# A change to a kernel

A Trainium2 kernel in raw Bass. Each change is traced through the code before it is run; then its result is given, and at the end why.

## The inputs

From the reference program:

~~~python
D_MODEL = 1024
BATCH = 1
SEQ = 512
DEPTH = 2
GRID_W = 64
CTX_LEN = 256
EPS = 1e-6
ROPE_BASE = 10000.0
CHUNK = 64
GLA_HEADS = 4
GLA_DK = D_MODEL // 16
GLA_DV = D_MODEL // 8
GLA_RANK = 16
GLA_TAU = 16.0
MLSTM_HEADS = 4
MLSTM_DH = D_MODEL // 8
MIX_WIDTH = GLA_HEADS * GLA_DV + MLSTM_HEADS * MLSTM_DH
EVEN_SIZES = (GLA_HEADS * GLA_DK, GLA_HEADS * GLA_DK, GLA_HEADS * GLA_DV, GLA_HEADS * GLA_DV, 2 * GLA_RANK,
              MLSTM_HEADS * MLSTM_DH, MLSTM_HEADS * MLSTM_DH, MLSTM_HEADS * MLSTM_DH, MLSTM_HEADS * MLSTM_DH,
              4 * MLSTM_HEADS)
EVEN_IN = sum(EVEN_SIZES)
NA_HEADS = 16
NA_DH = D_MODEL // NA_HEADS
NA_WIN_H = 8
NA_WIN_W = 16
D_FF = ((8 * D_MODEL // 3 + 255) // 256) * 256
FFN_CONV = 3
kernel_name = 'hybrid_gla_mlstm_natten_convffn_dit'
_drawn_inputs = setup_inputs
def setup_inputs(seed: int = 0) -> dict:
    key = jax.random.key(seed)
    ks = jax.random.split(key, 24)
    n_even = (DEPTH + 1) // 2
    n_odd = DEPTH // 2
    D = D_MODEL
    nrm = lambda k, shape, s: jax.random.normal(k, shape, jnp.float32) * s
    in_gate_b = nrm(ks[12], (n_even, 2, 1, MLSTM_HEADS), 0.1)
    fg_gate_b = jnp.linspace(3.0, 6.0, MLSTM_HEADS, dtype=jnp.float32)[None, None, None, :] + nrm(ks[13], (n_even, 2, 1, MLSTM_HEADS), 0.1)
    return {
        'x': nrm(ks[0], (BATCH, SEQ, D), 1.0),
        'c': nrm(ks[1], (BATCH, D), 1.0),
        'ctx': nrm(ks[2], (BATCH, CTX_LEN, D), 1.0),
        'c_ctx': nrm(ks[3], (D,), 1.0),
        'mod_w': nrm(ks[4], (DEPTH, D, 6 * D), 0.5 * D ** -0.5),
        'mod_b': nrm(ks[5], (DEPTH, 6 * D), 0.02),
        'norm_mix_w': 1.0 + nrm(ks[6], (DEPTH, D), 0.02),
        'norm_ffn_w': 1.0 + nrm(ks[7], (DEPTH, D), 0.02),
        'ev_w_in': nrm(ks[8], (n_even, D, EVEN_IN), D ** -0.5),
        'ev_w_out': nrm(ks[9], (n_even, MIX_WIDTH, D), MIX_WIDTH ** -0.5),
        'gla_a_up': nrm(ks[10], (n_even, 2, GLA_RANK, GLA_HEADS * GLA_DK), GLA_RANK ** -0.5),
        'gla_a_bias': nrm(ks[11], (n_even, 2, GLA_HEADS * GLA_DK), 0.1),
        'gla_norm_w': 1.0 + nrm(ks[14], (n_even, GLA_DV), 0.02),
        'ml_gate_bias': jnp.concatenate([in_gate_b, fg_gate_b], axis=2),
        'ml_norm_w': 1.0 + nrm(ks[15], (n_even, MLSTM_DH), 0.02),
        'na_w_qkv': nrm(ks[16], (n_odd, D, 3 * D), D ** -0.5),
        'na_w_out': nrm(ks[17], (n_odd, D, D), D ** -0.5),
        'na_rpb': nrm(ks[18], (n_odd, NA_HEADS, 2 * NA_WIN_H - 1, 2 * NA_WIN_W - 1), 0.05),
        'ffn_w_up': nrm(ks[19], (DEPTH, D, 2 * D_FF), D ** -0.5),
        'ffn_conv_w': nrm(ks[20], (DEPTH, FFN_CONV, D_FF), FFN_CONV ** -0.5),
        'ffn_conv_b': nrm(ks[21], (DEPTH, D_FF), 0.02),
        'ffn_w_down': nrm(ks[22], (DEPTH, D_FF, D), D_FF ** -0.5),
        'final_norm_w': 1.0 + nrm(ks[23], (D,), 0.02),
    }
def setup_inputs(seed=0):
    import zlib
    import numpy as np
    out = dict(_drawn_inputs(seed))
    spreads = {}
    factors = {'norm_mix_w': 6.264,
     'norm_ffn_w': 6.066,
     'gla_a_bias': 8.0,
     'gla_norm_w': 8.0,
     'ml_norm_w': 63.519,
     'na_rpb': 64.0,
     'ffn_conv_b': 8.0,
     'final_norm_w': 8.293}
    for name, (base, spread) in spreads.items():
        noise = np.random.default_rng([zlib.crc32(name.encode()), seed]).standard_normal(out[name].shape)
        drawn = base * np.exp(spread * noise) if base else spread * noise
        out[name] = __import__('jax').numpy.asarray(drawn.astype(out[name].dtype))
    for name, factor in factors.items():
        out[name] = (out[name] * factor).astype(out[name].dtype)
    return out
~~~

## The kernel

This version passes the check below. Parts that the changes do not touch are left out, as marked.

~~~python
from contextlib import ExitStack, contextmanager
import numpy as np
import concourse.bass as bass
from concourse import mybir
ALU = mybir.AluOpType
ACT = mybir.ActivationFunctionType
AX_X = mybir.AxisListType.X
F32 = mybir.dt.float32
F32R = mybir.dt.float32r
P = 128
D = 1024
KT = D // P
N_CTX, N_LAT = 256, 512
N_TOK = N_CTX + N_LAT
CTX, LAT = slice(0, N_CTX), slice(N_CTX, N_TOK)
TILES = N_TOK // P
# ... lines 17 to 19 left out
GLA_DK, ML_DH = 64, 128
HEADS = 4
# ... lines 22 to 29 left out
FT = D_FF // P
M_GROUP = 4
BLOCK = 1024
RAW_SLOTS, SPLIT_SLOTS = 4, 2
N_IN, N_V, N_OUT, N_UP, N_DOWN, N_QK = 21, 8, 8, 2 * FT, FT, 16
N_FIRST = 5
# ... lines 36 to 53 left out
MOD_TILES = 2 * MOD_PARTS * KT
MOD_FIRST = 2 * KT
S_MIX = MOD_TILES - MOD_FIRST
S_NO_CTX = 8 * KT - MOD_FIRST
assert S_MIX % 4 == 0 and S_UP0 + 40 < S_MIX < S_DOWN0
NEG = -1e30
V_NMIX, V_NFFN, V_NFIN = 0, 16, 32
V_MODB = 40
V_GLAN, V_MLN = V_MODB + MOD_TILES, V_MODB + MOD_TILES + 1
V_ABIAS = V_MLN + 1
V_CONV = V_ABIAS + 4
V_GATEB = V_CONV + 2 * FT * 4
V_CCOL = V_GATEB + 2
V_N = V_CCOL + 2 * KT
def raw_index(s):
    return 2 * s if s < S_MIX else S_MIX + s
# ... lines 70 to 91 left out
        self.sem, self.base, self.k, self.per, self.i = sem, 0, 0, 0, 0
# ... lines 93 to 96 left out
        self.whole, self.base = whole, base
    def at(self, n):
        return self.whole.sem, self.base + n
# ... lines 100 to 102 left out
    def one(self, signal):
        signal.k += 1
        self.newest = signal
        return signal.sem, 1
    def last(self):
        return self.newest.sem, self.newest.count()
# ... lines 109 to 119 left out
def build(nc, xT, start_d, vecs, consts_d, rope_d, reset_d, a_up_d, na_bias_d, c_rows, weights, rows_d, outT):
    ctx = ExitStack()
    with ctx:
        SB0 = 16512
        T = N_TOK * 4
        place = [SB0]
        def at(name, shape, off, dt=F32):
            assert off % 32 == 0
            return nc.alloc_sbuf_tensor_at(name, shape, dt, offset=off)
# ... lines 129 to 142 left out
        ident = take("ident", [P, P])
        ones = take("ones", [P, P])
        vec = take("vec", [P, V_N])
        modm = take("modm", [P, MOD_TILES, 2])
        amod = take("amod", [P, 4, KT, 2])
        epsc = take("epsc", [P, 1])
        rt = take("rt", [P, TILES])
        sc_one = take("sc_one", [P, KT])
# ... lines 151 to 153 left out
        ar = place[0]
        AR_END = 229344
        def norm_buffers(name, off):
            return (at(name + "_sq", [P, 2, N_TOK], off), at(name + "_nt", [P, 2, N_TOK], off + 2 * T),
                    at(name + "_acc", [P, N_TOK], off + 4 * T))
        first_norm = norm_buffers("first_norm", ar)
        later_norm = norm_buffers("later_norm", ar + FT * T)
# ... lines 161 to 166 stand in the diff
        rA = at("rA", [64, N_TOK], ar + 4 * T)
        rB = at("rB", [64, N_TOK], ar + 5 * T)
        rP = at("rP", [64, N_TOK], ar + 6 * T)
        rI = at("rI", [64, N_TOK], ar + 7 * T)
        gt = at("gt", [P, TILES, HEADS, P], ar + 8 * T)
        small = at("small", [P, N_TOK], ar + 8 * T)
        logs = [at(f"logs{i}", [P, N_TOK], ar + x * T) for i, x in enumerate((9, 6, 7))]
        reset = at("reset", [P, 2, N_TOK + 1], ar + 10 * T)
        x0 = ar + 12 * T + 32
# ... lines 176 to 205 left out
        sq = at("sq", [P, HEADS, P], cr + 14336)
# ... lines 207 to 229 left out
        ps = ctx.enter_context(nc.psum_tensor("ps", [P, 8, 512], F32))
        def sem(name):
            return Signal(ctx.enter_context(nc.semaphore(name)))
        vec_loaded, const_loaded, ident_loaded, out_stored, c_loaded = map(
            sem, ("vec_loaded", "const_loaded", "ident_loaded", "out_stored", "c_loaded"))
# ... lines 235 to 244 stand in the diff
        act_own, dve_own, pool_own = map(sem, ("act_own", "dve_own", "pool_own"))
        ones_ready, c_ready, pre_ready = map(sem, ("ones_ready", "c_ready", "pre_ready"))
        norm_root, norm_rt, norm_spread = map(sem, ("norm_root", "norm_rt", "norm_spread"))
        DIRECT = (KT - 1, KT - 1, 4, KT - 1, 4)
        acc_added, sq_ready_n, sq_summed, t_ready, u_hi, u_lo = map(sem, (
            "acc_added", "norm_sq_ready", "norm_sq_summed", "t_ready", "u_hi", "u_lo"))
        class Norm:
            def __init__(self, n, direct):
                self.cx_bank = 7 if n == 3 else 5
                self.sq, self.nt, self.acc = later_norm if n else first_norm
                self.direct = direct
# ... lines 256 to 262 left out
        norm = [Norm(n, direct) for n, direct in enumerate(DIRECT)]
        (in_act_took, in_dve_took, cx_took, xs_used, apre_done, apre_taken, apre_log, cum_ready, v_done, v_act, v_dve,
         rows_done, rows_taken, row_ln, row_args, row_exp, rows_stored, cols_turned, cols_taken,
         dec_exp, dec_ready, state_zero) = map(sem, (
# ... lines 267 to 269 left out
        ga_done, gsc_ready, gkt_done, gktok_ready, gkv_done, gS_ready, gT_ready, gi_done, go_taken = map(sem, (
            "ga_done", "gsc_ready", "gkt_done", "gktok_ready", "gkv_done", "gS_ready", "gT_ready", "gi_done", "go_taken"))
        mC_zero, ml_sc, ml_turned, lw_ready, mD_ready, mqs_ready, msc_ready, mks_ready = map(sem, (
            "mC_zero", "ml_sc", "ml_turned", "lw_ready", "mD_ready", "mqs_ready", "msc_ready", "mks_ready"))
        mC_ready, mh_done, mh_taken = map(sem, ("mC_ready", "mh_done", "mh_taken"))
        rP_loaded = [sem(f"rP_loaded{i}") for i in range(2)]
        rI_loaded = [sem(f"rI_loaded{i}") for i in range(2)]
        sq_ready, sq_added, rms_root, rms_ready, g_scaled, m_scaled = map(sem, (
            "sq_ready", "sq_added", "rms_root", "rms_ready", "g_scaled", "m_scaled"))
        g_turned, g_gated, m_turned, m_gated, u_half, g_hi, g_lo, m_hi, m_lo = map(sem, (
# ... lines 280 to 323 left out
        def tile(i):
            return slice(P * i, P * i + P)
        def halves(t):
            return ((CTX, 1), (LAT, 0))
        def blocks(eng_loop, per, count, body, first=4, last=0):
# ... lines 329 to 351 left out
        def hid_at(k, i, toks, step=8):
            if isinstance(i, int):
                return hid[:, k + step * i, toks]
            return hid[:, bass.ds(i * step + k, 1), toks].rearrange("p a n -> p (a n)")
        def cx_bank(n):
            return ps[:, 2 if n % 2 == 0 else 7, 0:N_CTX]
        def lat_of(layer, g, mm):
            bank = 3 + mm if g == 0 else (0, 1, 3, 4)[mm] if layer == 0 else (0, 1, 2, 7)[mm]
            return ps[:, bank, :]
        def ctx_of(mm):
            return ps[:, (2, 7)[mm // 2], 256 * (mm % 2):256 * (mm % 2) + 256]
        block = ctx.enter_context(nc.Block())
# ... lines 364 to 369 stand in the diff
                    sp.wait_ge(used.sem, least + 4 * i)
                src = weights[r] if isinstance(i, int) else \
                    weights[bass.ds(i * turn + r, 1), :, :].rearrange("a p n -> (a p) n")
                sp.dma_start(raw[:, r % 4, :], src).then_inc(raw_loaded[r % 4].sem, 16)
            def run(a, b, used, least):
                turns = (b - a) // 4
                if turns > 1:
                    with sp.Fori(0, turns) as i:
                        for n in range(4):
                            load(a + n, i, used, least + n)
                    a, least = a + 4 * turns, least + 4 * turns
                for n in range(b - a):
                    load(a + n, 0, used, least + n)
            def load_scale(k):
# ... lines 384 to 409 stand in the diff
            sp.dma_start(reset[:, :, :], reset_d).then_inc(const_loaded.sem, 16)
# ... lines 411 to 426 stand in the diff
                sp.dma_start(outT[:, k, :], fout[:, k, :]).then_inc(out_stored.sem, 16)
            sp.wait_ge(out_stored.sem, 16 * KT)
        @block.gpsimd
        def _(pool):
            own = Own(pool)
            pool.memset(ones[:, :], 1.0).then_inc(*own.one(ones_ready))
            pool.memset(epsc[:, :], EPS).then_inc(*own.one(ones_ready))
            def low(s, i):
                pool.wait_ge(*own.last())
                pool.wait_ge(hi_ready.sem, s_count(s, i))
                pool.tensor_tensor(wsp[:, s % 2, 1, :], raw[:, raw_index(s) % 4, :],
# ... lines 438 to 445 stand in the diff
            pool.wait_ge(xs_used.sem, 12)
            pool.wait_ge(*own.last())
            pool.memset(mC[:, :, :, :], 0.0).then_inc(*own.one(mC_zero))
            def weigh(un):
                (n, z, i), b = UNITS[un], un % 2
# ... lines 451 to 453 left out
                pool.tensor_tensor(mD[:, b, :, :], mD[:, b, :, :],
                                   cmask[:, 2 + z, :].unsqueeze(1).to_broadcast([P, HEADS, P]), ALU.add)\
# ... lines 456 to 481 left out
        def _(act):
            own = Own(act)
            def high(s, i=0):
# ... lines 485 to 492 left out
                act.activation(wsp[:, s % 2, 0, :], raw[:, raw_s % 4, :], ACT.Copy).then_inc(*own.one(hi_ready))
            act.wait_ge(vec_loaded.sem, 16)
            act.activation(vec[:, V_CCOL:V_CCOL + 2 * KT], vec[:, V_CCOL:V_CCOL + 2 * KT], ACT.Silu)\
# ... lines 496 to 498 left out
            def square(q, k, toks, updated):
                act.wait_ge(*own.last())
                act.wait_ge(*updated)
                if 3 <= k and k - 2 < q.direct:
                    act.wait_ge(*q.acc_added.at(k - 2))
                elif k >= 3:
# ... lines 505 to 525 stand in the diff
                for k in range(KT):
                    act.wait_ge(*q.t_ready.at(k + 1))
                    act.wait_ge(*own.last())
                    if toks != LAT:
                        act.activation(u[:, k, 0, CTX], q.nt[:, k % 2, CTX], ACT.Identity, bias=B(k, 1))\
                           .then_inc(*own.one(act_own))
                    dst, src = u[:, k, 0, LAT], q.nt[:, k % 2, LAT]
                    if permute:
                        act.activation(src, src, ACT.Identity, bias=B(k, 0)).then_inc(*own.one(act_own))
                        act.wait_ge(*own.last())
                        act.activation(dst.rearrange("p (g r c) -> p r g c", g=8, c=8),
                                       src.rearrange("p (r g c) -> p r g c", g=8, c=8), ACT.Copy)\
                           .then_inc(*own.one(q.hi_ready.whole))
                    else:
                        act.activation(dst, src, ACT.Identity, bias=B(k, 0)).then_inc(*own.one(q.hi_ready.whole))
            def out_projection(s0, q, f, toks):
                for m in range(N_OUT):
                    act.wait_ge(block_used.sem, s0 + m + 1)
                    high(s0 + m + 2)
                    if m:
                        square(q, m - 1, toks, (f.out_updated.sem, m))
                square(q, KT - 1, toks, (f.out_updated.sem, KT))
            def shift(layer, part):
                return lambda k, r: modm[:, (layer * MOD_PARTS + part) * KT + k, r:r + 1]
# ... lines 550 to 561 stand in the diff
            def log_sigmoid_parts(parts, rows, out_signal):
                act.wait_ge(*own.last())
                for src, to in parts:
                    act.activation(to[0:rows, :], src, ACT.Abs).then_inc(*own.one(act_own))
                act.wait_ge(*own.last())
                for src, to in parts:
                    act.activation(to[0:rows, :], to[0:rows, :], ACT.Exp, scale=-1.0).then_inc(*own.one(act_own))
                act.wait_ge(*own.last())
                for src, to in parts:
                    act.activation(to[0:rows, :], to[0:rows, :], ACT.Ln, bias=1.0).then_inc(*own.one(out_signal))
            def decay_taken(zp):
                b = 3 + 2 * (zp % 2)
                act.wait_ge(apre_done.sem, zp + 1)
                for t, bank, w in ((LAT, b, N_LAT), (CTX, b + 1, N_CTX)):
                    act.wait_ge(*own.last())
                    act.activation(cum[:, zp, t], ps[:, bank, 0:w], ACT.Identity,
                                   bias=vec[:, V_ABIAS + zp:V_ABIAS + zp + 1]).then_inc(*own.one(apre_taken))
# ... lines 579 to 582 left out
            def rows_evict():
                act.wait_ge(rows_done.sem, 2)
                for row, b, col in ((rA, 3, 0), (rB, 5, 1)):
                    for t, bank, w in ((LAT, b, N_LAT), (CTX, b + 1, N_CTX)):
                        act.wait_ge(*own.last())
                        act.activation(row[:, t], ps[0:64, bank, 0:w], ACT.Identity,
                                       bias=vec[0:64, V_GATEB + col:V_GATEB + col + 1]).then_inc(*own.one(rows_taken))
            def decay_exps(zp):
                act.wait_ge(cum_ready.sem, zp + 1)
                act.wait_ge(*own.last())
                act.activation(qd[:, zp, :], cum[:, zp, :], ACT.Exp, scale=1.0 / GLA_TAU).then_inc(*own.one(act_own))
                act.activation(kd[:, zp, :], cum[:, zp, :], ACT.Exp, scale=-1.0 / GLA_TAU).then_inc(*own.one(act_own))
# ... lines 595 to 600 left out
            def row_exps():
# ... lines 602 to 605 left out
                act.activation(rB[:, :], rB[:, :], ACT.Exp, scale=-1.0).then_inc(*own.one(row_exp))
# ... lines 607 to 652 left out
            for b in range(N_V):
# ... lines 654 to 668 left out
                for i in range(0, TILES, 2):
                    act.wait_ge(v_done.sem, TILES * cg + i + 1)
                    act.wait_ge(*own.last())
                    out, src = (dst[:, i, :], ps[:, i, :]) if cg == 0 else \
# ... lines 673 to 676 left out
            def states_decayed(s, c):
# ... lines 678 to 681 left out
                for z in range(2):
                    for p in range(GLA_PAIRS):
                        act.activation(gS[:, z, c, p, :], gT[:, z, p, :], ACT.Copy,
                                       scale=gdec[:, 2 * z + p, before(s, z, c):before(s, z, c) + 1])\
# ... lines 686 to 716 left out
            def squared(which, i):
                src = (gt, ml_t)[which]
# ... lines 719 to 730 left out
            def scaled(which, i, turn):
# ... lines 732 to 734 left out
                for hd in range(HEADS):
                    act.activation(dst[:, i, hd, :], dst[:, i, hd, :], ACT.Copy,
                                   scale=rms[:, stat(which, i), hd:hd + 1])\
# ... lines 738 to 794 left out
            def feed_forward(q, layer, s_up, s_down, toks):
                lo, w = (0, CW) if layer == 0 else (L0C, N_LAT)
                cv = V_CONV + layer * FT * 4
                def up(n, i):
                    j, par = n // 2, (n // 2) % 2
                    if n % 2 == 0:
# ... lines 801 to 815 left out
                        act.activation(conv[:, par, lo:lo + w], apad[:, par, lo + 1:lo + 1 + w], ACT.Identity,
                                       bias=c(3), scale=c(1)).then_inc(*own.one(q.c_ready))
# ... lines 818 to 898 left out
            for p in range(N_NA + 4):
# ... lines 900 to 916 left out
                if p >= 7 and p % 4 == 3:
                    m = (p - 7) // 4
                    act.wait_ge(o_done.sem, 2 * m + 2)
                    for n, (out, hi, lo) in enumerate(tokens_of(m)):
                        act.activation(hi, out, ACT.Copy).then_inc(*own.one(y_hi if n else act_own))
# ... lines 922 to 926 left out
        def _(dve):
            own = Own(dve)
            def modulate(m, i, cols=2):
# ... lines 930 to 934 left out
                for col in range(cols - 1, -1, -1):
                    out = modm[:, m, col:col + 1] if isinstance(i, int) else \
                        modm[:, bass.ds(i * 4 + m, 1), col:col + 1].rearrange("p a b -> p (a b)")
                    dve.scalar_tensor_tensor(out=raw[:, r % 4, :] if col == 0 else left[:, :], in0=raw[:, r % 4, :],
                                             scalar=1.0, in1=c[:, col, :], op0=ALU.mult, op1=ALU.mult,
                                             accum_out=out).then_inc(*own.one(mod_done if col == 0 else pre_ready))
            def take_mod(a, b):
                dve.wait_ge(*own.last())
                bias = vec[:, V_MODB + a:V_MODB + b].unsqueeze(2).to_broadcast([P, b - a, 2])
                dve.tensor_tensor(modm[:, a:b, :], modm[:, a:b, :], bias, ALU.add).then_inc(*own.one(dve_own))
            def norm_scale(idx):
# ... lines 946 to 948 left out
                w = vec[:, w0:w0 + KT].unsqueeze(2).to_broadcast([P, KT, 2])
                dve.wait_ge(*own.last())
                dve.scalar_tensor_tensor(out=amod[:, idx, :, :], in0=modm[:, sc:sc + KT, :], scalar=1.0, in1=w,
                                         op0=ALU.add, op1=ALU.mult).then_inc(*own.one(dve_own))
            def add_squares(q, k, toks):
                dve.wait_ge(*q.sq_ready.at(k + 1))
                dve.wait_ge(*own.last())
                dve.tensor_tensor(q.acc[:, toks], q.acc[:, toks], q.sq[:, k % 2, toks], ALU.add)\
                   .then_inc(*own.one(q.acc_added.whole))
            def normalise(q, idx, B, toks, permute=False):
                first = toks.start // P
# ... lines 960 to 966 stand in the diff
                    for k in range(KT):
                        dve.wait_ge(*own.last())
                        dve.scalar_tensor_tensor(out=fout[:, k, :], in0=h[:, k, LAT],
                                                 scalar=vec[:, V_NFIN + k:V_NFIN + k + 1], in1=spread[0],
                                                 op0=ALU.mult, op1=ALU.mult).then_inc(*own.one(q.t_ready.whole))
                    return
                for k in range(KT + 1):
                    if k < KT:
                        dve.wait_ge(*own.last())
                        for t, r in parts:
                            dve.scalar_tensor_tensor(out=q.nt[:, k % 2, t], in0=h[:, k, t],
                                                     scalar=amod[:, idx, k, r:r + 1], in1=spread[r],
                                                     op0=ALU.mult, op1=ALU.mult)\
                               .then_inc(*own.one(q.t_ready.whole if r == 0 else dve_own))
                    if k >= 1:
                        e = k - 1
                        dve.wait_ge(*q.hi_ready.at(e + 1))
                        dve.wait_ge(*own.last())
                        for t, r in parts:
                            src, hi, dst = q.nt[:, e % 2, t], u[:, e, 0, t].bitcast(F32), u[:, e, 1, t]
                            if permute and r == 0:
                                grid = lambda x: x.rearrange("p (g r c) -> p r g c", g=8, c=8)
                                dve.tensor_tensor(grid(dst), src.rearrange("p (r g c) -> p r g c", g=8, c=8),
                                                  grid(hi), ALU.subtract).then_inc(*own.one(q.lo_ready.whole))
                            else:
                                dve.scalar_tensor_tensor(out=dst, in0=src, scalar=B(e, r), in1=hi, op0=ALU.add,
                                                         op1=ALU.subtract)\
                                   .then_inc(*own.one(q.lo_ready.whole if r == 0 else dve_own))
            def shift(layer, part):
                return lambda k, r: modm[:, (layer * MOD_PARTS + part) * KT + k, r:r + 1]
            def scale_of(k):
                dve.wait_ge(sc_loaded[k].sem, 16)
                dve.wait_ge(*own.last())
                for col in (1, 0):
                    dve.scalar_tensor_tensor(out=start_w[:, 0, k, :] if col == 0 else left[:, :],
                                             in0=start_w[:, 0, k, :], scalar=1.0, in1=c_both[:, col, :],
                                             op0=ALU.mult, op1=ALU.mult, accum_out=modm[:, KT + k, col:col + 1])\
                       .then_inc(*own.one(mod_done if col == 0 else pre_ready))
                dve.wait_ge(*own.last())
                dve.scalar_tensor_tensor(out=amod[:, 0, k, :], in0=modm[:, KT + k, :], scalar=sc_one[:, k:k + 1],
# ... lines 1007 to 1030 stand in the diff
                        dve.wait_ge(*own.last())
                        for t, r in ((CTX, 1), (LAT, 0)):
                            dve.scalar_tensor_tensor(out=u[:, e, 1, t], in0=q.nt[:, e % 2, t], scalar=B(e, r),
                                                     in1=u[:, e, 0, t].bitcast(F32), op0=ALU.add, op1=ALU.subtract)\
                               .then_inc(*own.one(q.lo_ready.whole if r == 0 else dve_own))
            dve.memset(modm[:, :, :], 0.0).then_inc(*own.one(dve_own))
            dve.wait_ge(vec_loaded.sem, 16)
            dve.tensor_scalar(sc_one[:, :], vec[:, V_MODB + KT:V_MODB + 2 * KT], 1.0, None, ALU.add)\
               .then_inc(*own.one(dve_own))
# ... lines 1040 to 1049 left out
            def running_sum(zp):
# ... lines 1051 to 1053 left out
                dve.scalar_tensor_tensor(out=log[:, :], in0=cum[:, zp, :], scalar=0.0, in1=log[:, :],
                                         op0=ALU.min, op1=ALU.subtract).then_inc(*own.one(dve_own))
# ... lines 1056 to 1059 left out
                else:
                    dve.tensor_tensor_scan(cum[:, zp, ::-1], reset[:, 0, N_TOK:0:-1], log[:, ::-1], 0.0,
                                           ALU.mult, ALU.add).then_inc(*own.one(cum_ready))
            def turned(n):
# ... lines 1064 to 1068 left out
                dve.scalar_tensor_tensor(out=dst, in0=ps[:, n % 2, :], scalar=q_scale(n), in1=rope[:, cos, :],
                                         op0=ALU.mult, op1=ALU.mult).then_inc(*own.one(in_dve_took))
                dve.wait_ge(*own.last())
                dve.scalar_tensor_tensor(out=xs[:, :], in0=xs[:, :], scalar=q_scale(n), in1=rope[:, sin, :],
                                         op0=ALU.mult, op1=ALU.mult).then_inc(*own.one(dve_own))
# ... lines 1074 to 1146 left out
            for b in range(N_V):
# ... lines 1148 to 1165 left out
                for i in range(1, TILES, 2):
                    dve.wait_ge(v_done.sem, TILES * cg + i + 1)
                    dve.wait_ge(*own.last())
                    out, src = (dst[:, i, :], ps[:, i, :]) if cg == 0 else \
# ... lines 1170 to 1225 left out
            def numerators(un):
# ... lines 1227 to 1242 left out
                for hd in range(HEADS):
                    dst, src, w = ml_t[:, i, hd, :], out(hd, 0, ML_DH), mden[:, hd // 2, hd % 2:hd % 2 + 1]
# ... lines 1245 to 1454 left out
            dve.memset(nab[:, :, :, 0:N_CTX], 0.0).then_inc(*own.one(nab_zero))
# ... lines 1456 to 1460 left out
            for p in range(N_NA + 4):
                if p < N_NA:
                    j = p % NA_TILES
                    dve.wait_ge(bias_loaded[j].sem, 16 * (p // NA_TILES + 1))
                    for e in range(2 * p, 2 * p + 2):
# ... lines 1466 to 1469 left out
                        dve.tensor_tensor_reduce(out=nas[:, x, :], in0=ps[:, 2 * (p % 2) + par, :], in1=nab[:, j, par, :],
                                                 scale=-1.0, scalar=-NEG, op0=ALU.add, op1=ALU.min,
                                                 accum_out=nast[:, x, 0:1]).then_inc(*own.one(s_biased))
                if 1 <= p <= N_NA:
                    x = 2 * (p - 1) % NA_SLOTS
                    dve.wait_ge(p_exp.sem, 2 * p)
                    dve.reciprocal(nast[:, x:x + 2, 2], nast[:, x:x + 2, 1]).then_inc(*own.one(dve_own))
# ... lines 1477 to 1480 left out
                if p >= 7 and p % 4 == 3:
                    m = (p - 7) // 4
                    dve.wait_ge(y_hi.sem, m + 1)
                    for n, (out, hi, lo) in enumerate(tokens_of(m)):
                        dve.tensor_tensor(lo, out, hi.bitcast(F32), ALU.subtract).then_inc(*own.one(y_lo if n else dve_own))
            add_out(ffn[1], S_OUT1, 1, LAT)
            normalise(norm[3], 3, shift(1, 3), LAT)
            feed_forward(ffn[1], 1, S_UP1, S_DOWN1, LAT)
            normalise(norm[4], None, None, LAT)
# ... lines 1490 to 1496 stand in the diff
                    pe.wait_ge(*q.sq_ready.at(k + 1))
                    if k == q.direct - 1:
                        src = q.acc
                        if k:
                            pe.wait_ge(*q.acc_added.at(k))
                    else:
                        src = q.sq[:, k % 2, :]
                    for i in range(first, TILES):
                        mm = pe.matmul(ps[:, q.cx_bank, 2 * i:2 * i + 2], src[:, tile(i)], ones[:, 0:2],
# ... lines 1506 to 1516 stand in the diff
                for k in range(KT):
                    if ready is not None:
                        pe.wait_ge(*ready.at(k + 1))
                    for a, (wp, xp) in enumerate(PASSES):
                        w = wsp[:, s % 2, wp, tile(k)]
                        first, last = k == 0 and a == 0, k == KT - 1 and a == 2
                        if cx is not None:
                            pe.matmul(cx, w, x[:, k, xp, CTX], start=first, stop=last)
                        mm = pe.matmul(lat, w, x[:, k, xp, toks], start=first, stop=last)
                mm.then_inc(*own.one(block_used))
            def tokens(s, b, taken, done):
# ... lines 1528 to 1536 left out
                                           start=(k == 0 and a == 0), stop=(k == KT - 1 and a == 2),
                                           skip_group_check=True)
                        if k == KT - 1:
                            mm.then_inc(*own.one(done))
                if b < 3:
                    mm.then_inc(*own.one(block_used))
# ... lines 1543 to 1558 stand in the diff
                for o in range(2):
                    mm = pe.matmul(ps[0:2, 3 + o, :], vec[:, V_CCOL + 2 * k:V_CCOL + 2 * k + 2],
# ... lines 1561 to 1577 stand in the diff
                if k == 0:
                    pe.wait_ge(lo_ready.sem, s + 1)
                    if n >= 2:
                        pe.wait_ge(in_act_took.sem, n - 1)
                    if 3 <= n <= 14:
                        pe.wait_ge(in_dve_took.sem, n - 2)
                for a, (wp, xp) in enumerate(PASSES):
                    first, last = k == 0 and a == 0, k == KT - 1 and a == 2
                    mm = pe.matmul(ps[:, n % 2, :], wsp[:, s % 2, wp, tile(k)], u[:, k, xp, LAT], start=first, stop=last,
# ... lines 1587 to 1613 left out
            def first_part(n, k):
                if k == 0:
                    pe.wait_ge(lo_ready.sem, n + 1)
                if n == 0:
                    pe.wait_ge(*norm[0].lo_ready.at(k + 1))
                for a, (wp, xp) in enumerate(PASSES):
                    first, last, w = k == 0 and a == 0, k == KT - 1 and a == 2, wsp[:, n, wp, tile(k)]
# ... lines 1621 to 1649 left out
            for cg in range(2):
                first = lambda i: [(in_act_took, N_FIRST), (in_dve_took, N_FIRST - 1), (rows_taken, 4), (cx_took, N_FIRST)]
# ... lines 1652 to 1707 left out
            def columns(kind):
                pe.wait_ge(row_exp.sem, 3)
                src = (rW, rA, rB)[kind]
# ... lines 1711 to 1779 left out
            def out_first(m, ks):
                s = S_OUT0 + m
                pe.wait_ge(lo_ready.sem, s + 1)
                for k in ks:
                    for a, (wp, xp) in enumerate(PASSES):
                        w = wsp[:, s % 2, wp, tile(k)]
                        first, last = k == 0 and a == 0, k == KT - 1 and a == 2
# ... lines 1787 to 1842 left out
            def feed_forward(q, n, layer, s_up, s_down, toks):
# ... lines 1844 to 1850 left out
                def down_part(b, kk, mm_, lat, cx):
                    g, first = b // (FT // 2), b % (FT // 2) == 0 and kk == 0
# ... lines 1853 to 1863 left out
                def down(b):
                    g, first = b // (FT // 2), b % (FT // 2) == 0
# ... lines 1866 to 1905 left out
            for cg in range(2):
                first = lambda i: [(qk_taken, N_QK)]
# ... lines 1908 to 1928 left out
            def turn(p):
# ... lines 1930 to 2012 left out
def kernel(**inputs):
# ... lines 2014 to 2020 left out
    at = np.concatenate([[0], np.cumsum(sizes)])
# ... lines 2022 to 2031 left out
    def up(w):
        a, b = column_blocks(w[:, :D_FF]), column_blocks(w[:, D_FF:])
        return np.stack([a, b], axis=1).reshape(2 * FT, P, BLOCK)
    qkv = g["na_w_qkv"][0]
    stream += [up(g["ffn_w_up"][0]), row_blocks(g["ffn_w_down"][0])]
    stream += [column_blocks(qkv[:, :2 * D]), row_blocks(qkv[:, 2 * D:]), column_blocks(g["na_w_out"][0])]
    stream += [up(g["ffn_w_up"][1]), row_blocks(g["ffn_w_down"][1])]
    stream = np.concatenate(stream, axis=0)
    mods = np.concatenate([g["mod_w"][l].T.reshape(-1, P, D) for l in range(2)], axis=0)
# ... lines 2041 to 2047 stand in the diff
        vecs[:, V_NMIX + KT * l:V_NMIX + KT * l + KT] = by_part(g["norm_mix_w"][l])
        vecs[:, V_NFFN + KT * l:V_NFFN + KT * l + KT] = by_part(g["norm_ffn_w"][l])
        vecs[:, V_MODB + 48 * l:V_MODB + 48 * l + 48] = by_part(g["mod_b"][l])
        cv = np.stack([by_part(g["ffn_conv_w"][l, t]) for t in range(3)] + [by_part(g["ffn_conv_b"][l])], axis=2)
        vecs[:, V_CONV + 4 * FT * l:V_CONV + 4 * FT * l + 4 * FT] = cv.reshape(P, 4 * FT)
    vecs[:, V_NFIN:V_NFIN + KT] = by_part(g["final_norm_w"])
    vecs[:, V_GLAN] = g["gla_norm_w"][0]
    vecs[:, V_MLN] = g["ml_norm_w"][0]
    vecs[:, V_ABIAS:V_ABIAS + 4] = by_part(g["gla_a_bias"][0].reshape(-1))
# ... lines 2057 to 2077 left out
~~~

## The check

Each version is built for the chip and then run in the instruction-level simulator with its race detector on. The run must end, and the outputs must be finite and agree with the reference within bounds. A version can fail by a data race, a semaphore race, a deadlock, NaN or inf, wrong values, a read of memory that it has not written, or a refusal by the build. The simulator fills memory that was never written with NaN and refuses most reads of bytes that still belong to an earlier tile.

## Change 1, to the kernel above

~~~diff
--- before.py
+++ after.py
@@ -161,6 +161,7 @@
         fout = at("fout", [P, KT, N_LAT], ar + 5 * T)
         shrow = at("shrow", [P, D], ar + 5 * T)
         start_w = at("start_w", [P, 2, KT, BLOCK], ar + 5 * T + 4096)
+        start_s = at("start_s", [P, KT, 512], ar + 5 * T + 4096 + 4 * BLOCK * 4)
         mqk = at("mqk", [P, 8, N_TOK], ar)
         cum = at("cum", [P, 4, N_TOK], ar)
         rW = at("rW", [64, N_TOK], ar + 3 * T)
@@ -235,10 +236,11 @@
         x_again = [sem(f"x_again{i}") for i in range(2)]
         raw_loaded = [sem(f"raw_loaded{i}") for i in range(RAW_SLOTS)]
         x_loaded = [sem(f"x_loaded{i}") for i in range(4)]
-        sc_loaded = [sem(f"sc_loaded{i}") for i in range(KT)]
+        sc_loaded = [sem(f"sc_loaded{i}") for i in range(6)]
         sh_loaded = [sem(f"sh_loaded{i}") for i in range(KT // 2)]
         ccol_ready, sh_done, shrow_ready, sh_turned, sh_ready = map(sem, (
             "ccol_ready", "sh_done", "shrow_ready", "sh_turned", "sh_ready"))
+        sc_done, scrow_ready, sc_turned = map(sem, ("sc_done", "scrow_ready", "sc_turned"))
         bias_loaded = [sem(f"bias_loaded{i}") for i in range(NA_TILES)]
         hi_ready, lo_ready, block_used = map(sem, ("hi_ready", "lo_ready", "block_used"))
         mod_done = sem("mod_done")
@@ -364,6 +366,7 @@
         @block.sync
         def _(sp):
             sp.dma_start(vec[:, :], vecs).then_inc(vec_loaded.sem, 16)
+            sp.dma_start(ident[:, :], consts_d[:, 0:P]).then_inc(ident_loaded.sem, 16)
             sp.dma_start(c_both[:, :, :], c_rows).then_inc(c_loaded.sem, 16)
             def load(r, i, used, least, turn=4):
                 if used is not None:
@@ -384,26 +387,32 @@
                 sp.dma_start(start_w[:, 0, k, :], start_d[:, 0, k, :]).then_inc(sc_loaded[k].sem, 16)
             def load_x(j):
                 sp.dma_start(h[:, 2 * j:2 * j + 2, :], xT[:, 2 * j:2 * j + 2, :]).then_inc(x_loaded[j].sem, 16)
+            def load_shift(j):
+                sp.dma_start(start_w[:, 1, 2 * j:2 * j + 2, :], start_d[:, 1, 2 * j:2 * j + 2, :])\
+                  .then_inc(sh_loaded[j].sem, 16)
+            def load_scales(j):
+                sp.dma_start(start_w[:, 0, 4 + 2 * j:6 + 2 * j, :], start_d[:, 0, 4 + 2 * j:6 + 2 * j, :])\
+                  .then_inc(sc_loaded[4 + j].sem, 16)
             load_scale(0)
+            load_shift(0)
             load_scale(1)
             load_x(0)
             load_x(1)
             load_scale(2)
             load_x(2)
             load_x(3)
+            load_shift(1)
             load_scale(3)
-            for j in range(KT // 2):
-                sp.dma_start(start_w[:, 1, 2 * j:2 * j + 2, :], start_d[:, 1, 2 * j:2 * j + 2, :])\
-                  .then_inc(sh_loaded[j].sem, 16)
+            load_shift(2)
+            load_shift(3)
+            load_scales(0)
             load(raw_index(0), 0, None, 0)
-            sp.dma_start(ident[:, :], consts_d[:, 0:P]).then_inc(ident_loaded.sem, 16)
+            load_scales(1)
             load(raw_index(1), 0, None, 0)
-            for k in range(4, KT):
-                load_scale(k)
             for s in range(2):
                 load(raw_index(s) + 1, 0, None, 0)
-            sp.wait_ge(mod_done.sem, KT)
-            sp.wait_ge(sh_turned.sem, 1)
+            sp.wait_ge(mod_done.sem, HEADS)
+            sp.wait_ge(sc_turned.sem, 1)
             sp.dma_start(rope[:, :, :], rope_d).then_inc(const_loaded.sem, 16)
             sp.dma_start(sel[:, :, :], consts_d[:, P:2 * P].rearrange("p (a b) -> p a b", a=2)).then_inc(const_loaded.sem, 16)
             sp.dma_start(cmask[:, :, :], consts_d[:, 2 * P:6 * P].rearrange("p (a b) -> p a b", a=4)).then_inc(const_loaded.sem, 16)
@@ -411,16 +420,16 @@
             sp.dma_start(aup[:, :, :], a_up_d).then_inc(const_loaded.sem, 16)
             for s in range(2, 4):
                 load(raw_index(s), 0, lo_ready, s - 1)
-                load(raw_index(s) + 1, 0, mod_done, KT + s - 1)
+                load(raw_index(s) + 1, 0, mod_done, HEADS + s - 1)
             with sp.Fori(0, (S_MIX - 4) // 4) as i:
                 for s in range(4, 8):
                     load(raw_index(s), i, lo_ready, s - 1, turn=8)
-                    load(raw_index(s) + 1, i, mod_done, KT + s - 1, turn=8)
+                    load(raw_index(s) + 1, i, mod_done, HEADS + s - 1, turn=8)
             for s in range(S_MIX, S_MIX + 4):
                 if s % 2 == 0:
                     load(raw_index(s), 0, lo_ready, S_MIX - 1 + (s - S_MIX) // 2)
                 else:
-                    load(raw_index(s), 0, mod_done, S_MIX + KT - 1 + (s - S_MIX) // 2)
+                    load(raw_index(s), 0, mod_done, S_MIX + HEADS - 1 + (s - S_MIX) // 2)
             run(raw_index(S_MIX + 4), raw_index(S_END), lo_ready, S_MIX + 1)
             for k in range(KT):
                 sp.wait_ge(*norm[4].t_ready.at(k + 1))
@@ -438,8 +447,8 @@
                                    wsp[:, s % 2, 0, :].bitcast(F32), ALU.subtract).then_inc(*own.one(lo_ready))
             low(0, 0)
             low(1, 0)
-            pool.wait_ge(mod_done.sem, KT)
-            pool.wait_ge(sh_turned.sem, 1)
+            pool.wait_ge(mod_done.sem, HEADS)
+            pool.wait_ge(sc_turned.sem, 1)
             pool.memset(mv[:, :, :, ML_DH:ML_DH + 1], 1.0).then_inc(*own.one(ones_ready))
             for s in range(2, s_feat(P2_FIRST) + 2):
                 low(s, 0)
@@ -505,21 +514,15 @@
                     act.wait_ge(*q.sq_summed.at(k - q.direct))
                 dst = q.sq[:, k % 2, toks] if k else q.acc[:, toks]
                 act.activation(dst, h[:, k, toks], ACT.Square).then_inc(*own.one(q.sq_ready.whole))
-            def roots_of_all(q):
-                act.wait_ge(ones_ready.sem, 2)
-                act.wait_ge(*q.sq_summed.at(KT - q.direct + 1))
-                act.wait_ge(*own.last())
-                act.activation(q.acc[:, LAT], ps[:, 6, :], ACT.Sqrt, bias=epsc[:, 0:1], scale=1.0 / D)\
-                   .then_inc(*own.one(act_own))
-                act.activation(q.acc[:, CTX], ps[:, q.cx_bank, 0:N_CTX], ACT.Sqrt, bias=epsc[:, 0:1], scale=1.0 / D)\
-                   .then_inc(*own.one(norm_root))
-            def normalise(q, B, toks, permute=False):
+            def root(q, toks):
                 first = toks.start // P
                 act.wait_ge(ones_ready.sem, 2)
                 act.wait_ge(*q.sq_summed.at(KT - q.direct + 1))
                 act.wait_ge(*own.last())
                 act.activation(rt[:, first:], ps[:, q.cx_bank, 2 * first:2 * TILES:2], ACT.Sqrt, bias=epsc[:, 0:1],
                                scale=1.0 / D).then_inc(*own.one(norm_root))
+            def normalise(q, B, toks, permute=False):
+                root(q, toks)
                 if B is not None:
                     high_parts(q, B, toks, permute)
             def high_parts(q, B, toks, permute=False):
@@ -550,12 +553,15 @@
             all_tokens = slice(0, N_TOK)
             for k in range(KT):
                 square(norm[0], k, all_tokens, (x_loaded[k // 2].sem, 16))
-            roots_of_all(norm[0])
+            root(norm[0], all_tokens)
             high(0)
             act.wait_ge(sh_done.sem, 1)
             act.wait_ge(*own.last())
             act.activation(shrow[0:2, 0:512], ps[0:2, 3, :], ACT.Copy).then_inc(*own.one(act_own))
             act.activation(shrow[0:2, 512:1024], ps[0:2, 4, :], ACT.Copy).then_inc(*own.one(shrow_ready))
+            act.wait_ge(sc_done.sem, 1)
+            act.wait_ge(sh_turned.sem, 1)
+            act.activation(shrow[0:2, 0:512], ps[0:2, 7, :], ACT.Copy).then_inc(*own.one(scrow_ready))
             high(1)
             act.wait_ge(sh_ready.sem, 1)
             high_parts(norm[0], shift(0, 0), all_tokens)
@@ -960,7 +966,7 @@
                 dve.wait_ge(norm_root.sem, q.turn)
                 dve.wait_ge(*own.last())
                 dve.reciprocal(rt[:, first:], rt[:, first:]).then_inc(*own.one(norm_rt))
-                dve.wait_ge(norm_spread.sem, q.turn - 1)
+                dve.wait_ge(norm_spread.sem, q.turn)
                 spread = {0: ps[:, 6, :], 1: ps[:, q.cx_bank, 0:N_CTX]}
                 parts = ((CTX, 1), (LAT, 0)) if toks != LAT else ((LAT, 0),)
                 if idx is None:
@@ -1007,24 +1013,33 @@
                                          in1=vec[:, V_NMIX + k:V_NMIX + k + 1].to_broadcast([P, 2]),
                                          op0=ALU.add, op1=ALU.mult).then_inc(*own.one(dve_own))
             def first_operand(q, B):
+                spread = {0: ps[:, 6, :], 1: ps[:, q.cx_bank, 0:N_CTX]}
                 dve.wait_ge(norm_root.sem, q.turn)
                 dve.wait_ge(*own.last())
-                dve.reciprocal(q.acc[:, :], q.acc[:, :]).then_inc(*own.one(norm_rt))
+                dve.reciprocal(rt[:, :], rt[:, :]).then_inc(*own.one(norm_rt))
+                dve.wait_ge(norm_spread.sem, q.turn)
                 for k in range(KT + 1):
                     if k < KT:
                         dve.wait_ge(*own.last())
                         for t, r in ((CTX, 1), (LAT, 0)):
                             dve.scalar_tensor_tensor(out=q.nt[:, k % 2, t], in0=h[:, k, t],
-                                                     scalar=amod[:, 0, k, r:r + 1], in1=q.acc[:, t],
+                                                     scalar=amod[:, 0, k, r:r + 1], in1=spread[r],
                                                      op0=ALU.mult, op1=ALU.mult)\
                                .then_inc(*own.one(q.t_ready.whole if r == 0 else dve_own))
+                    if k == 2:
+                        dve.wait_ge(sc_turned.sem, 1)
+                        dve.tensor_tensor(modm[:, KT + 4:2 * KT, :], ps[:, 4, 0:8].rearrange("p (k r) -> p k r", r=2),
+                                          sc_one[:, 4:KT].unsqueeze(2).to_broadcast([P, 4, 2]), ALU.add)\
+                           .then_inc(*own.one(dve_own))
+                        dve.wait_ge(*own.last())
+                        dve.tensor_tensor(amod[:, 0, 4:KT, :], modm[:, KT + 4:2 * KT, :],
+                                          vec[:, V_NMIX + 4:V_NMIX + KT].unsqueeze(2).to_broadcast([P, 4, 2]), ALU.mult)\
+                           .then_inc(*own.one(dve_own))
                     if k == 1:
                         dve.wait_ge(sh_turned.sem, 1)
                         dve.tensor_tensor(modm[:, 0:KT, :], ps[:, 3, 0:2 * KT].rearrange("p (k r) -> p k r", r=2),
                                           vec[:, V_MODB:V_MODB + KT].unsqueeze(2).to_broadcast([P, KT, 2]), ALU.add)\
                            .then_inc(*own.one(sh_ready))
-                    if 1 <= k <= 4:
-                        scale_of(k + 3)
                     if k >= 1:
                         e = k - 1
                         dve.wait_ge(*q.hi_ready.at(e + 1))
@@ -1490,7 +1505,7 @@
         @block.tensor
         def _(pe):
             own = Own(pe)
-            def normalise(q, toks):
+            def sums(q, toks):
                 first = toks.start // P
                 pe.wait_ge(ones_ready.sem, 2)
                 for k in range(q.direct - 1, KT):
@@ -1506,11 +1521,16 @@
                                        start=(k == q.direct - 1 and i == first), stop=(k == KT - 1),
                                        skip_group_check=True)
                     mm.then_inc(*own.one(q.sq_summed.whole))
+            def spread(q, toks):
+                first = toks.start // P
                 pe.wait_ge(norm_rt.sem, q.turn)
                 for i in range(first, TILES):
                     out = ps[:, q.cx_bank, tile(i)] if i < N_CTX // P else ps[:, 6, tile(i - N_CTX // P)]
                     mm = pe.matmul(out, rt[:, i:i + 1].to_broadcast([P, P]), ident[:, :], start=True, stop=True)
                 mm.then_inc(*own.one(norm_spread))
+            def normalise(q, toks):
+                sums(q, toks)
+                spread(q, toks)
             PASSES = ((0, 0), (0, 1), (1, 0))
             def features(s, i, lat, cx, x, ready=None, toks=LAT):
                 pe.wait_ge(lo_ready.sem, s_count(s, i))
@@ -1543,16 +1563,6 @@
                 else:
                     pe.wait_ge(done.sem, done.count())
                     pe.nop().then_inc(*own.one(block_used))
-            def sums_of_all(q):
-                pe.wait_ge(ones_ready.sem, 2)
-                for k in (KT - 2, KT - 1):
-                    pe.wait_ge(*q.sq_ready.at(k + 1))
-                    if k == KT - 2:
-                        pe.wait_ge(*q.acc_added.at(k))
-                    src = q.acc if k == KT - 2 else q.sq[:, k % 2, :]
-                    for t, out in ((LAT, ps[:, 6, :]), (CTX, ps[:, q.cx_bank, 0:N_CTX])):
-                        mm = pe.matmul(out, ones[:, :], src[:, t], start=(k == KT - 2), stop=(k == KT - 1))
-                    mm.then_inc(*own.one(q.sq_summed.whole))
             def shift_part(k):
                 if k % 2 == 0:
                     pe.wait_ge(sh_loaded[k // 2].sem, 16)
@@ -1561,17 +1571,35 @@
                                    start_w[:, 1, k, 512 * o:512 * o + 512], start=(k == 0), stop=(k == KT - 1))
                 if k == KT - 1:
                     mm.then_inc(*own.one(sh_done))
+            def scale_part(k):
+                if k % 4 == 0:
+                    pe.wait_ge(sc_loaded[4 + k // 4].sem, 16)
+                mm = pe.matmul(ps[0:2, 7, :], vec[:, V_CCOL + 2 * k:V_CCOL + 2 * k + 2], start_s[:, k, :],
+                               start=(k == 0), stop=(k == KT - 1))
+                if k == KT - 1:
+                    mm.then_inc(*own.one(sc_done))
             pe.wait_ge(ccol_ready.sem, 1)
-            for k in range(2):
+            for k in range(4):
                 shift_part(k)
-            sums_of_all(norm[0])
-            for k in range(2, KT):
-                shift_part(k)
+            sums(norm[0], slice(0, N_TOK))
+            shift_part(4)
+            shift_part(5)
             pe.wait_ge(ident_loaded.sem, 16)
+            spread(norm[0], slice(0, N_TOK))
+            shift_part(6)
+            shift_part(7)
+            for k in range(4):
+                scale_part(k)
             pe.wait_ge(shrow_ready.sem, 1)
             for k in range(KT):
                 mm = pe.transpose(ps[:, 3, 2 * k:2 * k + 2], shrow[0:2, tile(k)], ident[0:2, 0:2])
             mm.then_inc(*own.one(sh_turned))
+            for k in range(4, KT):
+                scale_part(k)
+            pe.wait_ge(scrow_ready.sem, 1)
+            for k in range(4):
+                mm = pe.transpose(ps[:, 4, 2 * k:2 * k + 2], shrow[0:2, tile(k)], ident[0:2, 0:2])
+            mm.then_inc(*own.one(sc_turned))
             def project(q):
                 n, k = q // KT, q % KT
                 s = s_feat(n)
@@ -2041,7 +2069,9 @@
     mixed = np.stack([stream[:S_MIX], mods[MOD_FIRST:]], axis=1).reshape(-1, P, BLOCK)
     weights = np.concatenate([mixed, stream[S_MIX:]], axis=0)
     shifts = g["mod_w"][0][:, :D].reshape(KT, P, D)
-    start = np.stack([mods[KT:2 * KT], shifts]).transpose(2, 0, 1, 3)
+    scales = g["mod_w"][0][:, D + 512:2 * D].reshape(KT, P, 512).transpose(1, 0, 2).reshape(P, 4, D)
+    scales = np.concatenate([mods[KT:KT + 4].transpose(1, 0, 2), scales], axis=1)
+    start = np.stack([scales, shifts.transpose(1, 0, 2)], axis=1)
     by_part = lambda v: v.reshape(-1, P).T
     vecs = np.zeros((P, V_N), np.float32)
     for l in range(2):
~~~

### Trace

1. The hunks, in order.
- `start_s` [P, 8, 512] fp32 at `ar + 5T + 4096 + 16384`, inside `start_w`.
- `sc_loaded` shrinks to 6; new `sc_done`, `scrow_ready`, `sc_turned`.
- SP: `ident` load moved up; `load_shift`, `load_scales` added; loads reordered; the waits become `mod_done >= HEADS` and `sc_turned >= 1`; later `mod_done` thresholds drop from KT to HEADS.
- Pool: the same two waits change before the `mv` memset.
- ACT: `roots_of_all` removed, `root` split out; a new copy of bank 7 into `shrow[0:2, 0:512]`.
- DVE: `normalise` waits `norm_spread >= q.turn`; `first_operand` uses `rt` and banks 6 and 5; a new `k == 2` block reads bank 4; `scale_of(4..7)` removed.
- PE: `normalise` split into `sums` and `spread`; `sums_of_all` removed; `scale_part` writes bank 7; four transposes write bank 4.
- Host: `start[:, 0]` holds four row tiles, then the packed scale columns.

2. Layout of `start_s`. One `start_w[:, 0, k, :]` row is 1024 × 4 = 4096 B, so the offset 16384 is `start_w[:, 0, 4, :]`. `start_s` spans 8 × 512 × 4 = 16384 B, exactly rows 4..7, and nothing grows. The host array [P, 8, 512] reshaped to [P, 4, 1024] puts contraction tiles 2j and 2j+1 in row 4+j. Columns `D+512:2D` are scale tiles 4..7. The values match `start_s[:, k, :]`.

3. Who writes `start_s`? `load_scales(0)` writes rows 4:6, which is k = 0..3, on `sc_loaded[4]`. `load_scales(1)` writes rows 6:8, which is k = 4..7, on `sc_loaded[5]`. `scale_part(0)` waits `sc_loaded[4] >= 16` and `scale_part(4)` waits `sc_loaded[5] >= 16`, so both reads follow their DMA. The bytes are written under the name `start_w`, never under `start_s`. Both are fixed-offset tensors made by `at`; whether the simulator accepts that read is not settled by a printed line, and it stays an open risk.

4. Removed waits. `scale_of(4..7)` carried `sc_loaded[k]` waits and four `mod_done` increments. The printed removal covers k = 4..7, so the first scales now give 4 increments (the calls for 0..3 are in lines left out). Thresholds `HEADS + s - 1` shift by the same 4: for s = 2 the value 9 becomes 5, still the first `modulate`. `sums_of_all` waited `ones_ready`, `sq_ready(7)`, `acc_added(6)`, `sq_ready(8)`; `sums` with direct = 7 runs k = 6, 7 and makes the same waits. It gives two `sq_summed` increments, and `root` waits `KT - 7 + 1 = 2`. `norm_spread` now gains one increment for norm 0, which agrees with `q.turn` replacing `q.turn - 1`.

5. Bank 5. `sums` writes columns 0..11, with `start` only at k = 6, i = 0; the other columns find cleared bits and overwrite, and k = 7 adds. ACT reads it after `sq_summed`. `spread` overwrites it after `norm_rt`, which follows `norm_root`. `ident_loaded` is waited just before `spread`. DVE reads banks 5 and 6 after `norm_spread >= 1`, one PSUM input per instruction. Meanwhile PE writes banks 3, 4 and 7, so no bank is shared there.

6. Bank 7 and `shrow`. PE's group of eight matmuls ends with `sc_done`. ACT waits `sc_done` and `sh_turned` before overwriting `shrow[0:2, 0:512]`. The PSUM page of the Trainium skill states that matmuls complete in program order, so `sh_turned` on the last transpose covers all eight reads. ACT's earlier write of those bytes is covered through `shrow_ready`, then `sh_turned`. Bank 4 was read by ACT before `shrow_ready`, which PE waits before both sets of transposes. These close.

7. Deadlock? PE order: shifts 0..3, `sums`, shifts 4..5, `spread` (needs `norm_rt`), shifts 6..7, scales 0..3, eight transposes, scales 4..7, four transposes. ACT order: squares, `root`, `high(0)`, `sh_done`, `sc_done`, `high(1)`, `sh_ready`, `high_parts`. DVE gives `norm_rt` at the head of `first_operand`, `sh_ready` at k = 1, and waits `sc_turned` at k = 2. ACT's `scrow_ready` precedes `high_parts` and needs only PE. `high(1)` needs a raw load issued before SP's first wait. No cycle appears in the printed lines.

8. The `k == 2` block on DVE. The trip begins with `dve.wait_ge(*own.last())`, then two `scalar_tensor_tensor` writes of `q.nt[:, 0]`. ACT's read of that slot at k = 0 is covered by `hi_ready.at(1)`, waited at trip 1. Then `sc_turned`, and `modm[:, 12:16, :] = ps[:, 4, 0:8] + sc_one[:, 4:8]`. `sc_one` already holds bias + 1, so `amod = modm * w` equals the old `(modm + sc_one) * w`. The memset of `modm` lies behind several `own.last()` waits. The second instruction has its own wait, and `amod[:, 0, 4]` is first read at trip 4 behind another. Do later readers see the changed `modm[:, 12:16]`? Only `amod[:, 0]` used it in the printed lines.

9. Who reuses bank 4 after DVE's new read? `apre` and `rows` use banks 3..6, and they consume a product of `u`. PE waits `norm[0].lo_ready.at(k + 1)` in `first_part`; `lo_ready.at(2)` is incremented in trip 2 after the block, behind `own.last()`. Any matmul that needs all eight k is therefore later. The output banks of `first_part` are in lines left out. `cx_bank(n)` gives banks 2 and 7 for the context half; n = 1 would write bank 7, which follows `scrow_ready` in PE order, so ACT's read is finished.

10. Do `first_part` outputs touch banks 5 and 6 while DVE still reads them? In the old code DVE read `q.acc`, and banks 5 and 6 were free after `norm_root`. DVE now reads them through trip 7. The printed `project` writes `ps[:, n % 2, :]`, banks 0 and 1, and `cx_bank` gives 2 and 7. `rows_evict` and `decay_taken` take banks 3..6 from products that come after `u`. The matmul lines of `first_part` are left out, so no conflict is shown.

11. Arena reuse. SP loads `rope`, `reset` and others after `mod_done >= 4` and `sc_turned >= 1`. `reset` sits at `ar + 10T` = 30720, inside `start_w`, which runs from 19456 to 84992. Readers of `start_w`: `scale_of(0..3)`, whose column-0 instruction is the last access and raises `mod_done`; the shift and scale matmuls, all before `sc_turned` on PE. The DMA writes into it were each waited by those readers: `sc_loaded[0..3]` on DVE, the rest on PE. Pool's memset of `mv` has the same pair of waits. The old `mod_done >= 8` also implied DVE had reached trip 4; the norm buffers span 0..5T = 15360, and `x0` = 12T + 32 lies above them. The placements of `rope`, `sel`, `cmask`, `aup`, `mv` are left out.

12. Operands. `scale_part` uses fp32 [128, 2] against [128, 512], one bank, two partitions. The transposes take [2, 128] fp32 into two columns each, without accumulation. The broadcast inputs start at partition 0.

13. Weighing. No printed line shows an unordered access, a cycle or a wrong value. The riskiest new access is the reload of the arena over `start_s`, closed by `sp.wait_ge(sc_turned.sem, 1)`. The read through the alias `start_s` and the longer life of banks 5 and 6 remain the open risks. The forecast is a pass.

Verdict before the run: it passes the check (chance of passing: 66 in 100).

### Result

The version read memory that it had not written, or went out of bounds.

~~~text
RuntimeError: Attempt to read data for sbuf tensor start_s_74 (id: 31) accessed memory that's potentially conflicting with
  - start_w_73 (line 128, 
~~~

## Trying a fix

Step 3 found it: the refused read names `start_s_74` (id 31), in `scale_part`, and the bytes belong to `start_w_73`, which both `load_scales` calls write. The message is cut after "line 128". Reading through `start_w` supplies one owner and leaves the loads alone.

~~~diff
--- before.py
+++ after.py
@@ -162,5 +162,4 @@
         shrow = at("shrow", [P, D], ar + 5 * T)
         start_w = at("start_w", [P, 2, KT, BLOCK], ar + 5 * T + 4096)
-        start_s = at("start_s", [P, KT, 512], ar + 5 * T + 4096 + 4 * BLOCK * 4)
         mqk = at("mqk", [P, 8, N_TOK], ar)
         cum = at("cum", [P, 4, N_TOK], ar)
@@ -1575,5 +1574,6 @@
                 if k % 4 == 0:
                     pe.wait_ge(sc_loaded[4 + k // 4].sem, 16)
-                mm = pe.matmul(ps[0:2, 7, :], vec[:, V_CCOL + 2 * k:V_CCOL + 2 * k + 2], start_s[:, k, :],
+                mm = pe.matmul(ps[0:2, 7, :], vec[:, V_CCOL + 2 * k:V_CCOL + 2 * k + 2],
+                               start_w[:, 0, 4 + k // 2, 512 * (k % 2):512 * (k % 2) + 512],
                                start=(k == 0), stop=(k == KT - 1))
                 if k == KT - 1:
~~~

Contraction tile k sits in row `4 + k // 2` at column `512 * (k % 2)`, the same bytes as before, now read under the name that wrote them. The waits on `sc_loaded[4]` and `sc_loaded[5]` still cover rows 4:6 and 6:8. No count or placement grows. A second fault may have been hidden: the longer life of banks 5 and 6 and the earlier arena reload rest on left-out lines. A pass is still likely. Chance of passing: 86 in 100.

The patched version passed the check.

The run confirms that reading through `start_w` satisfies the check and that it had hidden no second fault that the check reports; the patched version was not run on a chip. The patch only quiets the check: the matmuls read the same bytes, at offset 16384 + 2048k inside `start_w`, behind the same waits. It gives up nothing of the change but the name `start_s`. The two risks that the try named, banks 5 and 6 and the arena reload, raised nothing.

## Why change 1 failed

The deciding rule comes from the check's statement: most reads of bytes that still belong to an earlier tile are refused. Before the change, `scale_of(4..7)` read rows 4 to 7 under the name that the loads wrote.

Only the checker objects. The Trainium skill, "DMA: Bandwidth & Descriptors", states that the full count of 16 means the data has landed, and PE waits for it before each group of four reads.

The trace in hindsight. Step 3 reached the cause and let it go: "whether the simulator accepts that read is not settled by a printed line, and it stays an open risk." That sentence overlooks a printed line. The description of the check says that the simulator refuses most reads of bytes that still belong to an earlier tile, and `load_scales` against `scale_part` shows that case on every schedule. The step gave weight to matching addresses and DMA waits, which do not decide ownership.

Step 13 kept the alias read among the open risks but still forecast a pass, and it called the arena reload the riskiest new access, above a certain fault. The byte counts of steps 2 and 11 recount correctly. The other open risk, DVE reading banks 5 and 6 through trip 7, stands unchanged in the patched version and raised nothing in the simulator.

To carry over. When a change adds a fixed-offset SBUF tensor over an existing one to get another shape, find writes under the new name that cover the bytes of each read before it. If every write uses the old name, the simulator refuses most such reads, however well addresses and semaphores agree.
